# A change to a kernel

A Trainium2 kernel in raw Bass. Each change is traced through the code before it is run; then its result is given, and at the end why.

## The inputs

From the reference program:

~~~python
D_MODEL = 2048
BATCH = 1
SEQ = 256
DEPTH = 2
N_A_LAYERS = DEPTH // 2
N_B_LAYERS = DEPTH - N_A_LAYERS
SSM_WIDTH = D_MODEL // 2
SSM_GROUP = 16
SSM_GROUPS = SSM_WIDTH // SSM_GROUP
SSM_STATE = 64
DT_MIN = 0.001
DT_MAX = 0.1
N_HEADS = 16
HEAD_DIM = 128
N_KV_HEADS = 4
HEADS_PER_KV = N_HEADS // N_KV_HEADS
ATTN_WIDTH = N_HEADS * HEAD_DIM
KV_WIDTH = N_KV_HEADS * HEAD_DIM
N_BRANCH = 3
CMP_BLOCK = 32
CMP_STRIDE = 16
SEL_BLOCK = 64
N_SELECT = 16
WINDOW = 512
Q_BLOCK = 64
B_IN_WIDTH = ATTN_WIDTH * (1 + N_BRANCH) + N_BRANCH * N_HEADS
LN_EPS = 1e-5
DEEPNORM_ALPHA = (2 * DEPTH) ** 0.25
DEEPNORM_BETA = (8 * DEPTH) ** -0.25
MASK_VALUE = -1e30
FORCE_SCORE = 1e6
DEPTH_2 = 1
EPS = 1e-6
CHUNK = 64
A_HEADS = 8
A_DK = 128
A_DV = 128
A_WIDTH = A_HEADS * A_DV
B_QK_HEADS = 4
B_V_HEADS = 8
B_DK = 128
B_DV = 128
B_WIDTH = B_V_HEADS * B_DV
CONV = 4
B_CONV_CH = 2 * B_QK_HEADS * B_DK + B_WIDTH
MIX_WIDTH = A_WIDTH + B_WIDTH
P_HEADS = 8
N_KEYS = 128
P_DKEY = 256
def setup_inputs(seed=0):
    out = dict(first_inputs(seed))
    for name, value in second_inputs(seed + 1).items():
        if name != "x":
            out[name + "_2"] = value
    return out
def setup_inputs(seed=0):
    import zlib
    import numpy as np
    out = dict(_drawn_inputs(seed))
    spreads = {}
    factors = {'a_lam_re': 64.0,
     'a_lam_im': 29.016,
     'a_log_dt': 31.488,
     'a_b_re': 34.808,
     'a_b_im': 36.864,
     'a_c_re': 34.184,
     'a_c_im': 34.304,
     'a_b_glu': 61.037,
     'cmp_pos_k': 64.0,
     'cmp_pos_v': 8.0,
     'hgrn_norm_g_2': 57.886,
     'gdn_norm_g_2': 58.392,
     'final_norm_g_2': 24.596,
     'ffn_norm_g_2': 19.873}
    for name, (base, spread) in spreads.items():
        noise = np.random.default_rng([zlib.crc32(name.encode()), seed]).standard_normal(out[name].shape)
        drawn = base * np.exp(spread * noise) if base else spread * noise
        out[name] = jnp.asarray(drawn.astype(out[name].dtype))
    for name, factor in factors.items():
        out[name] = (out[name] * factor).astype(out[name].dtype)
    return out
~~~

## The kernel

This version passes the check below. Parts that the changes do not touch are left out, as marked.

~~~python
import itertools
from collections import namedtuple
from contextlib import ExitStack
import numpy as np
import concourse.bass as bass
from concourse import mybir
F32 = mybir.dt.float32
F32R = mybir.dt.float32r
BF16 = mybir.dt.bfloat16
U32 = mybir.dt.uint32
ALU = mybir.AluOpType
ACT = mybir.ActivationFunctionType
AX = mybir.AxisListType
P = 128
T = 256
TT = T // P
D = 2048
KC = D // P
PIECES = 4
PIECE = 1024
RAW = 3
SLOTS = 6
BANKS = 3
BANK = 512
E = D // 2
# ... lines 26 to 30 left out
SCALE = float(HD) ** -0.5
# ... lines 32 to 36 left out
CH = 32
NCH = P // CH
BVH, BQH = 8, 4
PH, NKEY, TOPK = 8, 128, 16
# ... lines 41 to 68 left out
WORK0 = LOW0 + SLOTS * PIECE // 2
X_HIGH = SLOTS * PIECE
SMALL_HIGH = X_HIGH + KC * T
ROUNDED = SMALL_HIGH + 1024
KINDS = [[(i, half, kk) for i in order for half in range(2) for kk in range(KC // PIECES)]
         for order in ((0, 1, 2), (2, 1, 0))]
# ... lines 75 to 80 left out
def token_products(w, x, ws, xs):
    return tuple((b, a) for a, b in channel_products(w, x, ws, xs))
Stage = namedtuple("Stage", "sync tensor scalar vector gpsimd last_rows last_squares", defaults=(None,) * 3)
def ring(c):
    return c - PIECES * sum(c >= PIECES * (t + 1) for t in FIRST_TILES)
def place_before(c):
    before = c - SLOTS
# ... lines 88 to 93 left out
    def __call__(self, ins, sem=None):
        sem = self.own if sem is None else sem
# ... lines 96 to 99 left out
class Kernel:
    def __init__(self, nc, ctx, ins, out):
        self.nc, self.ctx, self.ins, self.out, self.part = nc, ctx, ins, out, []
        self.mem = ctx.enter_context(nc.sbuf_tensor("mem", [P, MEM], F32))
        self.rounded = ctx.enter_context(nc.sbuf_tensor("rounded", [P, ROUNDED], F32R))
        self.ps = ctx.enter_context(nc.psum_tensor("ps", [P, 8, BANK], F32))
        self.landed = [self.sem(f"piece_landed_{s}") for s in range(RAW)]
        self.high_done = self.sem("high_done")
        self.low_done = self.sem("low_done")
        self.multiplied = self.sem("multiplied")
        self.bank_free = self.sem("bank_free")
# ... lines 111 to 121 left out
        self.spare = self.at(2 * P - WORK0, 8)
        self.part = []
    def sem(self, name):
        handle = self.nc.alloc_semaphore(name)
        self.part.append(handle)
        return handle
    def owned(self):
        own, self.part = self.part, []
# ... lines 130 to 134 left out
    def clear(self, pool, sems, past):
        pool.wait_ge(self.multiplied, past)
        for s in sems:
            pool.sem_clear(s)
        self.nc.gpsimd.memset(self.spare[:, 7:8], 0.0).then_inc(self.cleared, 1)
# ... lines 140 to 142 left out
    def split_x(self, low, at=0, n=KC * T):
        return self.rounded[:, X_HIGH + at:X_HIGH + at + n], self.at(low, n // 2).bitcast(BF16)
    def split_small(self, low, n, at=0):
# ... lines 146 to 148 left out
    def parts(self, s):
        low = LOW0 + s * PIECE // 2
        return self.rounded[:, s * PIECE:(s + 1) * PIECE], self.mem[:, low:low + PIECE // 2].bitcast(BF16)
# ... lines 152 to 157 left out
    def stream(self, sp, upto, ahead=RAW):
        upto = min(PIECES * upto + ahead, PIECES * AT_EXPERTS + RAW)
        while self.issued < upto:
# ... lines 161 to 166 left out
            if i >= RAW and groups >= 2 and not PIECES * AT_GLU <= i < PIECES * AT_A_OUT:
                with sp.Fori(0, groups) as g:
                    for j in range(RAW):
                        sp.wait_ge(self.low_done, g * RAW + (i + j - RAW + 1))
                        sp.dma_start(self.raw(ring(i + j) % RAW),
                                     src[bass.ds(g * RAW + (i + j + shift), 1)].rearrange("a p n -> (a p) n")
                                     ).then_inc(self.landed[ring(i + j) % RAW], 16)
                self.issued += groups * RAW
            else:
                if i >= RAW:
                    sp.wait_ge(self.low_done, i - RAW + 1)
                sp.dma_start(self.raw(ring(i) % RAW), src[source(i) + shift]).then_inc(self.landed[ring(i) % RAW], 16)
                self.issued += 1
    def high(self, act, c, m=0, per=0):
        r = ring(c)
        act.wait_ge(self.landed[r % RAW], (m * (per // RAW) + (r // RAW + 1)) * 16)
        if c >= SLOTS:
            act.wait_ge(self.multiplied, m * per + (place_before(c) + 1))
        self.nc.scalar.copy(self.parts(r % SLOTS)[0], self.raw(r % RAW)).then_inc(self.high_done, with_skipped(c))
    def low(self, dve, c, m=0, per=0):
        r = ring(c)
        wh, wl = self.parts(r % SLOTS)
        dve.wait_ge(self.high_done, m * per + (c + 1))
        self.nc.vector.tensor_tensor(wl, self.raw(r % RAW), wh.bitcast(F32),
                                     ALU.subtract).then_inc(self.low_done, with_skipped(c))
    def tiles(self, eng, n, body, loop=True):
        groups = n // BANKS if loop else 0
        done = 0
        if groups >= 2:
            with eng.Fori(0, groups) as g:
                for j in range(BANKS):
                    body(g * BANKS + j, j, g)
            done = groups * BANKS
        for j in range(done, n):
            body(j, j, 0)
    def piece_products(self, c, part, bank, act, kind):
        products = channel_products if kind == "channel" else token_products
        for n, (i, half, kk) in enumerate(KINDS[part % 2]):
            kc = part * (KC // PIECES) + kk
            if kind == "channel":
                ws = slice(kk * 256 + half * P, kk * 256 + half * P + P)
                xs = slice(kc * T, (kc + 1) * T)
            else:
                ws = slice(kk * 256, (kk + 1) * 256)
                xs = slice(kc * T + half * P, kc * T + half * P + P)
            a, b = products(self.parts(ring(c) % SLOTS), act, ws, xs)[i]
            mm = self.nc.tensor.matmul(self.ps[:, bank, half * 256:half * 256 + 256], a, b,
                                       start=(part == 0 and n == 0),
                                       stop=(part == PIECES - 1 and n == len(KINDS[0]) - 1), skip_group_check=True)
        return mm
    def piece(self, pe, c, act, kind):
        t, part = divmod(c, PIECES)
        if part == 0:
            pe.wait_ge(self.bank_free, t + 1)
        pe.wait_ge(self.low_done, c + 1)
        self.piece_products(c, part, t % BANKS, act, kind).then_inc(self.multiplied, 1)
    def multiply(self, pe, first, n, act, kind, ready=None):
        def body(t, j, g):
            bank = (first + j) % BANKS
            pe.wait_ge(self.bank_free, g * BANKS + (first + j + 1))
            for part in range(PIECES):
                c = PIECES * (first + j) + part
                if ready is not None:
                    pe.wait_ge(ready, part + 1)
# ... lines 231 to 236 stand in the diff
            kc = part * (KC // PIECES) + kk
            a, b = token_products(self.parts(ring(c) % SLOTS), act, slice(kk * 256, (kk + 1) * 256),
                                  slice(kc * T + tt * P, kc * T + tt * P + P))[i]
            mm = self.nc.tensor.matmul(self.ps[:, bank, 0:256], a, b, start=(part == 0 and n == 0),
                                       stop=(part == PIECES - 1 and n == len(order) - 1))
        return mm
    def split_and_drain(self, eng, first, n, split, emit=None):
        def pieces(c, g):
            for part in range(PIECES):
                split(eng, PIECES * (first + c) + part, g, PIECES * BANKS)
        def drain(t, j, g):
            if emit:
                eng.wait_ge(self.multiplied, g * PIECES * BANKS + PIECES * (first + j + 1))
                emit((first + j) % BANKS, t).then_inc(self.bank_free, 1)
# ... lines 251 to 257 left out
        tt, c = divmod(b, 4)
# ... lines 259 to 269 left out
    def half_row(self, tt, h):
        return slice(tt * D + h * 1024, tt * D + h * 1024 + 1024), slice(h * 1024, h * 1024 + 1024)
# ... lines 272 to 283 left out
class FirstTile:
    def __init__(self, k, index, x, flat, pieces, banks, packed):
        self.k, self.index, self.tile = k, index, FIRST_TILES[index]
        self.packed = k.at(packed, KC * T // 2).bitcast(BF16)
# ... lines 288 to 291 left out
        for part in range(PIECES):
            sp.dma_start(self.pieces[:, part * PIECE:(part + 1) * PIECE],
                         k.ins[name][k.issued + shift]).then_inc(k.first_in, 16)
            k.issued += 1
    def turn(self, pe, src, tt, h):
        k = self.k
        pe.wait_ge(k.normed, 4 * self.index + 2 * tt + h + 1)
        for q in (2 * h, 2 * h + 1):
            if tt:
                pe.wait_ge(k.flattened, 8 * self.index + q + 1)
            for i in range(4):
                at = tt * D + (4 * q + i) * P
                mm = k.nc.tensor.transpose(k.ps[:, self.banks[q], i * P:(i + 1) * P], src[:, at:at + P], k.ident)
            mm.then_inc(k.turned, 1)
    def products(self, pe, tt, part):
# ... lines 307 to 313 stand in the diff
            to = half * 256 + tt * P
            mm = k.nc.tensor.matmul(k.ps[:, self.tile % BANKS, to:to + P], self.pieces[:, w_at:w_at + P],
                                    self.flat[:, x_at:x_at + P], start=(tt == 0 and part == 0 and kk == 0 and half == 0),
                                    stop=(tt == 1 and part == PIECES - 1 and kk == KC // PIECES - 1 and half == 1),
                                    skip_group_check=True)
        if tt:
            mm.then_inc(k.multiplied, 1)
    def flatten(self, act, tt, q):
        k = self.k
        act.wait_ge(k.turned, 8 * self.index + 4 * tt + q + 1)
        k.nc.scalar.copy(k.turned_bank(self.flat, 4 * tt + q),
                         k.ps[:, self.banks[q], :].rearrange("p (c n) -> p c n", n=P)).then_inc(k.flattened, 1)
    def high(self, act, part):
        k, cols = self.k, slice(part * 1024, part * 1024 + 1024)
        act.wait_ge(k.flattened, 8 * self.index + 4 + part + 1)
        k.nc.scalar.copy(self.x[0][:, cols], self.flat[:, cols]).then_inc(k.x_high, 1)
    def low(self, dve, part):
        k, cols = self.k, slice(part * 1024, part * 1024 + 1024)
        dve.wait_ge(k.x_high, PIECES * self.index + part + 1)
        k.nc.vector.tensor_tensor(self.x[1][:, cols], self.flat[:, cols], self.x[0][:, cols].bitcast(F32),
                                  ALU.subtract).then_inc(k.x_low, 1)
    def pack(self, eng, copy, part):
        k, cols = self.k, slice(part * 1024, part * 1024 + 1024)
        eng.wait_ge(k.x_high, PIECES * self.index + part + 1)
        copy(self.packed[:, cols], tops(self.x[0], cols.start, cols.stop)).then_inc(k.x_packed, 1)
    def x_packed(self, pe):
        pe.wait_ge(self.k.x_packed, PIECES * (self.index + 1))
        return (*self.x, self.packed)
    def x_ready(self, pe, part):
        pe.wait_ge(self.k.x_low, PIECES * self.index + part + 1)
class Residual:
    def __init__(self, k, index, first, n, act, x, scale, dst, stats, loads):
        self.index = index
# ... lines 347 to 352 stand in the diff
    def drained(self, j):
        return self.first + j + 1 + BANKS
    def fetch(self, sp, upto):
        for i, (to, name, layer) in enumerate(self.loads):
            self.k.stream(sp, self.first + 2 + 2 * i, ahead=0)
            src = self.k.ins[name]
            sp.dma_start(to, src if layer is None else src[layer]).then_inc(self.rows_in, 16)
        self.k.stream(sp, upto, ahead=0)
    def part(self, pe, part, low, value):
        pe.wait_ge(low, value)
# ... lines 363 to 371 stand in the diff
                    pe.wait_ge(k.low_done, c + 1)
                mm = k.row_products(c, part, self.row_bank(tt), self.act, tt)
                if tt:
                    mm.then_inc(k.multiplied, 1)
# ... lines 376 to 385 stand in the diff
        else:
            dve.wait_ge(k.multiplied, PIECES * (t + 1))
        out = k.nc.vector.scalar_tensor_tensor(
            out=self.dst[:, at:at + 256], in0=self.x[:, at:at + 256], scalar=self.scale,
            in1=k.ps[:, self.row_bank(tt), 0:256], op0=ALU.mult, op1=ALU.add)
        if tt == 0:
            v(out, k.rows_drained)
            dve.wait_ge(self.rows_in, 16 * len(self.loads))
        else:
            out.then_inc(k.bank_free, 1)
            dve.wait_ge(k.bank_free, self.drained(n - 1))
        if self.scale != 1.0:
            to = 6 * n * tt + 6 * (n - 1)
            v(k.nc.vector.bn_stats(self.stats[:, to:to + 6], self.dst[:, at:at + 256]))
    def square(self, a, tt, j):
        at = tt * D + j * 256
        a(self.k.nc.scalar.activation(self.stats[:, 64:320], self.dst[:, at:at + 256], ACT.Square,
# ... lines 403 to 415 stand in the diff
    def first_low(self, dve):
        for c in range(RAW):
            self.k.low(dve, PIECES * self.first + c)
    def high(self, act):
        k, n = self.k, self.n
        a = k.stepper(act, k.astep)
        def squares(j):
            act.wait_ge(k.bank_free, self.drained(j))
            for tt in range(TT):
                self.square(a, tt, j)
        for j in range(n):
            for c in self.pieces(j):
# ... lines 428 to 435 stand in the diff
        v = k.stepper(dve, k.vstep)
        def rows(a, j):
            return a.rearrange("p (a n) -> p a n", a=TT)[:, :, j * 256:(j + 1) * 256]
# ... lines 439 to 445 stand in the diff
                    out=rows(self.dst, j - 1), in0=rows(self.x, j - 1), scalar=self.scale,
                    in1=k.ps[:, t % BANKS, :].rearrange("p (a n) -> p a n", a=TT), op0=ALU.mult,
                    op1=ALU.add).then_inc(k.bank_free, 1)
                if self.scale != 1.0:
                    dve.wait_ge(k.bank_free, self.drained(j - 1))
                    for tt in range(TT):
                        at = 6 * n * tt + 6 * (j - 1)
                        own = tt * D + (j - 1) * 256
                        v(k.nc.vector.bn_stats(self.stats[:, at:at + 6], self.dst[:, own:own + 256]))
MAGIC = float(3 << 22)
TWO_PI = (6.28125, 0.00193500518798828125, 3.0199159819e-07)
STEP = 4
NG = T // STEP
S5_TMP, S5_M0, S5_UZ, S5_COS, S5_SIN, S5_PAR = 0, 2048, 4096, 8192, 10240, 12288
S5_B, S5_B2, S5_BT, S5_CT, S5_XLOW, S5_M1 = 13312, 15360, 17408, 25600, 35840, 33792
S5_GEL, S5_H0, S5_SMALL = 13312, 37888, 38912
LN_G, LN_B, LN_ST = 16384, 18432, 20480
# ... lines 463 to 466 left out
def s5_mixer(k):
    nc, ps, ins = k.nc, k.ps, k.ins
# ... lines 469 to 472 left out
    q = {name: k.at(S5_PAR + 32 * i, 32) for i, name in enumerate(names)}
# ... lines 474 to 479 left out
    for block, of in ((cs1, "c s ns"), (power[0], "cr ci nci"), (power[1], "ar ai nai")):
        for i, name in enumerate(of.split()):
# ... lines 482 to 499 left out
    rows, dst = k.at(8192, 4096), k.at(12288, 4096)
    xs, z_done, g_high, g_low, sig_done, y_done, y_high, y_low = (k.sem(n) for n in (
        "x_rows z_silu g_high g_low sigmoids y_gated y_high y_low").split())
    rows_in, stats = k.sem("ln_rows"), k.at(LN_ST, 48)
    G0, A0, N_GA = PIECES * AT_GLU, PIECES * AT_A_OUT, PIECES * (N_GLU + N_A_OUT)
    half = lambda a, h: a[:, 1024 * h:1024 * h + 1024]
# ... lines 506 to 509 left out
        k.sem(n) for n in ("dt_ready angle_ready trig_ready c_negated cleared b_dense c_dense dense_ready expanded "
                           "bases coefficients").split())
# ... lines 512 to 543 left out
    def scalar(act):
# ... lines 545 to 586 left out
        zero = k.spare[:, 0:1]
# ... lines 588 to 592 left out
        def drain(t):
            act.wait_ge(k.multiplied, PIECES * (t + 1))
            dst, src = uz[:, t * BANK:(t + 1) * BANK], ps[:, t % BANKS, :]
            if t < N_A_IN // 2:
                dst = dst.rearrange("p (b l n) -> p b l n", b=2, l=STEP)
                src = src.rearrange("p (b n l) -> p b l n", b=2, l=STEP)
            nc.scalar.copy(dst, src).then_inc(k.bank_free, 1)
# ... lines 600 to 618 left out
        for h in range(2):
            for s in range(4):
                rows = slice(32 * s, 32 * s + 32)
                dst = mats[h].rearrange("p (n c) -> p n c", c=P)[rows, :, 32 * s:32 * s + 32]
                src = ps[rows, 2 + h, 0:4 * NEAR * 32].rearrange("p (n c) -> p n c", c=32)
                nc.scalar.copy(dst, src).then_inc(m_copied, 1)
# ... lines 625 to 638 left out
        for h in range(2):
            act.wait_ge(y_sum, 2 * h + 2)
            for n in range(2):
                j = 4 * h + 2 * n
                dst = gel[:, j * T:(j + 2) * T].rearrange("p (b n l) -> p b l n", b=2, l=STEP)
                src = ps[:, Y_BANK[h] + n, :].rearrange("p (b l n) -> p b l n", b=2, l=STEP)
                nc.scalar.activation(dst, src, ACT.Gelu_apprx_tanh).then_inc(gelu_done, 1)
# ... lines 646 to 648 left out
        for n in range(N_GLU):
# ... lines 650 to 652 left out
            act.wait_ge(k.multiplied, G0 + 6 + 2 * n)
            for sub in range(4):
                j = 4 * n + sub
                last = nc.scalar.activation(sig[:, j * T:(j + 1) * T],
                                            ps[:, t % BANKS + 3 * (sub // 2), (sub % 2) * T:(sub % 2) * T + T],
# ... lines 658 to 665 left out
        nc.scalar.activation(k.spare[:, 4:6], k.spare[:, 0:2], ACT.Sqrt)
    def tensor(pe):
# ... lines 668 to 679 left out
        def sums(h):
            for j in range(4 * h, 4 * h + 4):
                for c in range(2):
                    for l in range(STEP):
                        for s in range(4):
                            rows = slice(32 * s, 32 * s + 32)
# ... lines 686 to 702 left out
        def direct(h):
            pe.wait_ge(m_ready, 1)
            for j in range(4 * h, 4 * h + 4):
                nc.tensor.matmul(y_at(j), skips[:, j * P:(j + 1) * P], uz[:, j * T:(j + 1) * T],
                                 start=(j % 2 == 0), stop=False, skip_group_check=True)
                for d in range(NEAR):
                    nc.tensor.matmul(y_at(j)[:, d * NG:NEAR * NG], mat(j, d), uz[:, j * T:j * T + (NEAR - d) * NG],
                                     start=False, stop=False, skip_group_check=True)
        def outputs(h, sp):
# ... lines 712 to 714 left out
            for jj in range(4):
                j = 4 * h + jj
                for l in range(STEP):
                    for c in range(2):
                        for s in (2 * sp, 2 * sp + 1):
# ... lines 720 to 722 left out
                            mm = nc.tensor.matmul(y_at(j)[32 * s:32 * s + 32, l * NG + late:(l + 1) * NG],
# ... lines 724 to 726 left out
                                                  skip_group_check=True)
            mm.then_inc(y_sum, 1)
        def gated_piece(piece, t, part, parts, low, glu):
            pe.wait_ge(k.low_done, piece + 1)
            pe.wait_ge(low, 1 + part // 2)
            for i, kk, sub in itertools.product(range(3), range(ECH // PIECES), range(4 if glu else 2)):
                c = part * (ECH // PIECES) + kk
                if glu:
                    out = ps[:, t % BANKS + 3 * (sub // 2), (sub % 2) * T:(sub % 2) * T + T]
                    a, b = channel_products(k.parts(piece % SLOTS), parts,
                                            slice(kk * 512 + sub * P, kk * 512 + sub * P + P),
                                            slice(c * T, (c + 1) * T))[i]
                else:
                    out = ps[:, t % BANKS + 3 * sub, :]
                    a, b = token_products(k.parts(piece % SLOTS), parts, slice(kk * 512, (kk + 1) * 512),
                                          slice(c * T + sub * P, c * T + sub * P + P))[i]
                mm = nc.tensor.matmul(out, a, b, start=(c == 0 and i == 0 and (not glu or sub % 2 == 0)),
                                      stop=(c == ECH - 1 and i == 2 and (not glu or sub % 2 == 1)),
                                      skip_group_check=True)
            mm.then_inc(k.multiplied, 1)
# ... lines 747 to 752 left out
        for c in range(PIECES * N_A_IN):
            if c < PIECES:
                pe.wait_ge(x_low, c + 1)
            k.piece(pe, c, xT, "channel")
            if c in TURN_AFTER:
                turn(TURN_AFTER.index(c))
            if c == PIECES * (N_A_IN - 1) - 1:
                pe.wait_ge(k.bank_free, AT_A_IN + 6 + BANKS)
# ... lines 761 to 765 left out
        pe.wait_ge(k.bank_free, AT_A_IN + N_A_IN + BANKS)
# ... lines 767 to 784 left out
        for sub in range(TT):
            for part in range(PIECES):
                piece = PIECES * t + part
                if sub == 0:
                    pe.wait_ge(k.low_done, piece + 1)
                for i, kk in itertools.product(range(3), range(ECH // PIECES)):
                    c = part * (ECH // PIECES) + kk
                    a, b = token_products(k.parts(piece % SLOTS), yy_parts, slice(kk * 512, (kk + 1) * 512),
                                          slice(c * T + sub * P, c * T + sub * P + P))[i]
                    mm = nc.tensor.matmul(ps[:, t % BANKS + 3 * sub, :], a, b, start=(c == 0 and i == 0),
                                          stop=(c == ECH - 1 and i == 2))
                if sub:
                    mm.then_inc(k.multiplied, 1)
            if sub == 0:
                mm.then_inc(k.rows_done, 1)
    def gpsimd(pool):
        g = k.stepper(pool, k.gstep)
        tt = nc.gpsimd.tensor_tensor
# ... lines 803 to 808 left out
        def double(src, dst):
            g(tt(blocks(p96), blocks(src), wide(of(src, 0), 3), ALU.mult))
            g(tt(q["p3"], of(src, 1), of(src, 1), ALU.mult))
            g(tt(of(dst, 0), of(p96, 0), q["p3"], ALU.subtract))
            return tt(dst[:, 32:96], p96[:, 32:96], p96[:, 32:96], ALU.add)
# ... lines 814 to 827 left out
        order = lambda a: a.rearrange("p (h j s) -> p h s j", j=4, s=4)
        flat = lambda a: a.rearrange("p (h s j) -> p h s j", s=4, j=4)
        g(nc.gpsimd.tensor_copy(flat(q["dec"]), order(q["m4"])), decay)
        g(nc.gpsimd.tensor_copy(flat(level[0]), order(cs4)), coefs)
        for n in range(5):
            g(double(level[n], level[n + 1]), coefs)
    def vector(dve):
        v = k.stepper(dve, k.vstep)
        for _ in range(BANKS):
            v(nc.vector.memset(k.spare[:, 0:4], 0.0), k.bank_free)
        del v.n[id(k.bank_free)]
        tt, ts_, stt = nc.vector.tensor_tensor, nc.vector.tensor_scalar, nc.vector.scalar_tensor_tensor
# ... lines 840 to 843 left out
        def x_low_of(n):
            dve.wait_ge(x_high, n + 1)
            cols = slice(n * 1024, (n + 1) * 1024)
# ... lines 847 to 855 left out
        for part in TWO_PI[1:]:
# ... lines 857 to 928 left out
        def unit(h, sp):
# ... lines 930 to 939 left out
            for c in range(2):
                at = slice(512 * c, 512 * c + 512)
# ... lines 942 to 944 left out
            if u in (1, 2):
                dve.wait_ge(k.multiplied, PIECES * N_A_IN)
# ... lines 947 to 970 left out
        for h in range(2):
            dve.wait_ge(sig_done, 3 * h + 3)
            dve.wait_ge(k.bank_free, AT_GLU + h + 1 + BANKS)
# ... lines 974 to 978 left out
        for n in range(N_A_OUT - 1):
            t = AT_A_OUT + n
            more(4)
            dve.wait_ge(k.multiplied, PIECES * (t + 1))
            for tt_ in range(TT):
                cols = slice(tt_ * D + n * 512, tt_ * D + n * 512 + 512)
                last = stt(out=dst[:, cols], in0=rows[:, cols], scalar=ALPHA,
                           in1=ps[:, t % BANKS + 3 * tt_, :], op0=ALU.mult, op1=ALU.add)
# ... lines 987 to 990 left out
            dve.wait_ge(k.bank_free, t + 1 + BANKS)
            for tt_ in range(TT):
                cols = slice(tt_ * D + n * 512, tt_ * D + n * 512 + 512)
                v(nc.vector.bn_stats(stats[:, 24 * tt_ + 6 * n:24 * tt_ + 6 * n + 6], dst[:, cols]))
    def last_rows(dve, v, tt_):
        n = N_A_OUT - 1
        t = AT_A_OUT + n
        cols = slice(tt_ * D + n * 512, tt_ * D + n * 512 + 512)
        if tt_ == 0:
            dve.wait_ge(k.rows_done, 1)
        else:
            dve.wait_ge(k.multiplied, PIECES * (t + 1))
        out = nc.vector.scalar_tensor_tensor(out=dst[:, cols], in0=rows[:, cols], scalar=ALPHA,
                                             in1=ps[:, t % BANKS + 3 * tt_, :], op0=ALU.mult, op1=ALU.add)
# ... lines 1005 to 1007 left out
        else:
            out.then_inc(k.bank_free, 1)
            dve.wait_ge(k.bank_free, t + 1 + BANKS)
        v(nc.vector.bn_stats(stats[:, 24 * tt_ + 6 * n:24 * tt_ + 6 * n + 6], dst[:, cols]))
# ... lines 1012 to 1024 left out
def small_product(k, x, w, n, width, out, tt):
    for c in range(KC):
        mm = k.nc.tensor.matmul(out[:, tt * width:tt * width + n], x[:, c * T + tt * P:c * T + tt * P + P],
                                w[:, c * n:(c + 1) * n], start=(c == 0), stop=(c == KC - 1))
# ... lines 1029 to 1031 left out
def attention(k, before):
    nc, ps = k.nc, k.ps
# ... lines 1034 to 1036 left out
    first, n_pieces = PIECES * AT_KV, PIECES * N_ATT
# ... lines 1038 to 1071 left out
        tt, h = STEPS[i]
# ... lines 1073 to 1076 left out
        at = (tile + g // 2) * BANK + kb * 256 + (g % 2) * HD
# ... lines 1078 to 1083 left out
    def sync(sp):
# ... lines 1085 to 1087 left out
        sp.wait_ge(k.multiplied, PIECES * AT_KV)
# ... lines 1089 to 1094 left out
    def tensor(pe):
        at = [PIECES]
# ... lines 1097 to 1100 left out
                use = hT if n < 2 * PIECES or kind(n) == "token" else (*hT, tile.packed)
# ... lines 1102 to 1131 left out
        def outputs(i):
# ... lines 1133 to 1136 left out
            bank = ps[:, 6 + i % 2, :]
# ... lines 1138 to 1145 left out
        def turn_rows(b, j):
            for c in range(2):
                for tt in range(TT):
                    to = (2 * j + c) * T + tt * P
# ... lines 1150 to 1154 left out
        for part in range(PIECES - 1):
# ... lines 1156 to 1161 left out
        for part in range(PIECES):
# ... lines 1163 to 1225 left out
    def scalar(act):
        a = k.stepper(act, k.astep)
        at = [PIECES]
        def drain(s):
            act.wait_ge(k.multiplied, first + PIECES * (s + 1))
            if s < N_KV + 8:
                to = (KV + s * BANK) if s < N_KV else QT + (s - N_KV) * BANK
            else:
                m, b = divmod(s - N_KV - 8, 3)
                to = Z + (8 * b + m) * BANK
            nc.scalar.copy(k.at(to, BANK), ps[:, (AT_KV + s) % BANKS, :]).then_inc(k.bank_free, 1)
# ... lines 1237 to 1260 left out
        def scale(i):
# ... lines 1262 to 1284 left out
        for part in range(PIECES):
# ... lines 1286 to 1305 left out
        for p in range(AT_STEP[0], n_pieces + 1):
            upto(p)
            if p in (AT_STEP[0] + 1, AT_STEP[0] + 2):
                tt = p - AT_STEP[0] - 1
                act.wait_ge(c_raised, tt + 1)
                nc.scalar.activation(ce[:, tt * 240:(tt + 1) * 240], ce[:, tt * 240:(tt + 1) * 240], ACT.Exp,
                                     scale=SCALE).then_inc(c_exp, 1)
# ... lines 1313 to 1323 left out
        def y_high(j):
            act.wait_ge(full, j + 1)
            act.wait_ge(k.multiplied, first + n_pieces - 3 + j // 2)
# ... lines 1327 to 1338 left out
        at = [PIECES]
# ... lines 1340 to 1403 left out
        for tt in range(TT):
# ... lines 1405 to 1411 left out
        for part in range(PIECES):
# ... lines 1413 to 1483 left out
def second_mixers(k, before):
    nc, ps = k.nc, k.ps
# ... lines 1486 to 1493 left out
    first, n_pieces = PIECES * AT_IN2, PIECES * N_IN2
# ... lines 1495 to 1509 left out
    half = lambda a, f: a[:, f * 1024:(f + 1) * 1024]
# ... lines 1511 to 1544 left out
    squared, mean, root, gated, full, split = (k.sem("gn_" + n) for n in
# ... lines 1546 to 1566 left out
    def tensor(pe):
        at = [PIECES]
# ... lines 1569 to 1572 left out
                use = xT if n < 2 * PIECES or kind(n) == "token" else (*xT, tile.packed)
# ... lines 1574 to 1577 left out
        def turn(n):
            b, tt = divmod(n, 2)
            bank = 4 + n if n < 4 else 3
# ... lines 1581 to 1605 left out
        for part in range(PIECES):
# ... lines 1607 to 1611 left out
        for part in range(PIECES):
# ... lines 1613 to 1639 left out
        for tt in range(TT):
# ... lines 1641 to 1656 left out
        for lv in range(1, NL):
            for f in range(2):
# ... lines 1659 to 1662 left out
                for n in range(8):
                    to = f * 1024 + n * P
                    mm = nc.tensor.matmul(block_of(4, n), cm[:, to:to + P], um[:, to:to + P], start=True, stop=True)
                mm.then_inc(q_sum, 1)
                if lv > 1:
                    if lv == 2:
                        pe.wait_ge(qk_read, TT)
                    for n in range(8):
                        to = f * 1024 + n * P
# ... lines 1672 to 1676 left out
                for n in range(8):
                    to = f * 1024 + n * P
# ... lines 1679 to 1710 left out
        for tt in range(TT):
            for c in range(NCH):
                for h in range(AH):
                    to = h * T + tt * P + c * CH
# ... lines 1715 to 1729 left out
        for cc in range(HG_CH):
# ... lines 1731 to 1747 left out
            if cc:
                for h, (b, cols) in enumerate(outs):
                    to = h * T + cc * CH
# ... lines 1751 to 1754 left out
        def turn_mix(i):
# ... lines 1756 to 1760 left out
            for c in range(2):
                for tt in range(TT):
                    kc = 2 * b + c
# ... lines 1764 to 1779 left out
    def scalar(act):
        a = k.stepper(act, k.astep)
        at = [PIECES]
        def drain(s):
            act.wait_ge(k.multiplied, first + PIECES * (s + 1))
            bank = ps[:, (AT_IN2 + s) % BANKS, :]
# ... lines 1786 to 1793 left out
            else:
                dst = z[1 if s < 24 else 0].rearrange("p (t n) -> p t n", t=TT)
# ... lines 1796 to 1824 left out
        def square(tt, h):
            own = k.half_row(tt, h)[0]
            act.wait_ge(h2_ready, 2 * tt + h + 1)
            a(nc.scalar.activation(xn[:, own], h2[:, own], ACT.Square,
                                   accum_out=row_sums[:, 2 * tt + h:2 * tt + h + 1]), rows_summed)
# ... lines 1830 to 1845 left out
        for part in range(PIECES):
            tile.high(act, part)
            upto(part + 1)
        for part in range(PIECES):
# ... lines 1850 to 1868 left out
        a(nc.scalar.activation(nm, nm, ACT.Exp, scale=-1.0), d_exp)
# ... lines 1870 to 1941 left out
        def squares(i, tt):
            for h in range(8):
                to, o = tt * D + i * 1024 + h * P, 16 * i + 8 * tt + h
                a(nc.scalar.activation(sq[:, h * P:(h + 1) * P], mix[:, to:to + P], ACT.Square,
                                       accum_out=nst[:, o:o + 1]), squared)
# ... lines 1947 to 1959 left out
        for tt in range(TT):
# ... lines 1961 to 1970 left out
        def mix_high(i):
            b = MIX_TURN[i]
            act.wait_ge(full, i + 1)
            act.wait_ge(k.multiplied, first + n_pieces - 3 + b // 2)
# ... lines 1975 to 1985 left out
        part = k.at(W_BETA, T)
# ... lines 1987 to 1996 left out
    def vector(dve):
        v = k.stepper(dve, k.vstep)
        tt_, ts_, stt = nc.vector.tensor_tensor, nc.vector.tensor_scalar, nc.vector.scalar_tensor_tensor
        at = [PIECES]
# ... lines 2001 to 2049 left out
        for part in range(PIECES):
# ... lines 2051 to 2128 left out
        for tt in range(TT):
# ... lines 2130 to 2193 left out
        for tt in range(TT):
# ... lines 2195 to 2226 left out
        for tt in range(TT):
# ... lines 2228 to 2242 left out
        def gate(i, tt, at=0, n=1024):
            own = mix[:, tt * D + i * 1024 + at:tt * D + i * 1024 + at + n]
            v(tt_(own, own, z[i][:, tt * 1024 + at:tt * 1024 + at + n], ALU.mult), gated)
        for cc in range(HG_CH - 1):
# ... lines 2247 to 2259 left out
            if cc == 0:
                dve.wait_ge(squared, 16)
# ... lines 2262 to 2266 left out
        for tt in range(TT):
            rooted(1, tt)
            upto(AT_CHUNKS + CHUNK_GAP * HG_CH + tt)
        dve.wait_ge(squared, 32)
# ... lines 2271 to 2278 left out
        for tt in range(TT):
# ... lines 2280 to 2325 left out
def peer(k, before):
    nc, ps = k.nc, k.ps
# ... lines 2328 to 2333 left out
    fin_in, fin_squared, fin_mean, fin_root, fin_recip, fin_scaled, out_first, out_second, out_stored = (
        k.sem("fin_" + n) for n in "rows squares means roots reciprocals scaled first second stored".split())
# ... lines 2336 to 2342 left out
    at = lambda i, n=512: k.at(TOPS + 512 * i, n)
# ... lines 2344 to 2368 left out
    WITH_UP = PAIRS - LEAD
# ... lines 2370 to 2373 left out
    LAST_BANK = (3, 1, 2, 0, 4, 5, 6, 7)
# ... lines 2375 to 2401 left out
    def sync(sp):
        def load(c, tile, part, m=0, looped=False):
            sp.wait_ge(k.low_done, m * PER + (c - RAW + 1))
# ... lines 2405 to 2419 left out
        sp.wait_ge(k.bank_free, AT_WQ + BANKS)
# ... lines 2421 to 2427 left out
        sp.dma_start(k.out[:, 0:D], final[:, 0:D]).then_inc(out_stored, 16)
        sp.wait_ge(out_second, 2)
        sp.wait_ge(out_first, 2)
        sp.dma_start(k.out[:, D:2 * D], final[:, D:2 * D]).then_inc(out_stored, 16)
        sp.wait_ge(out_stored, 16 * TT)
    def tensor(pe):
        def scores(h):
            pe.wait_ge(k.bank_free, AT_WQ + h + 1 + BANKS)
            if h >= 5:
                pe.wait_ge(copied, h - 4)
            for tt in range(TT):
                for c in (2 * h, 2 * h + 1):
                    to = tt * 256 + (c % 2) * P
# ... lines 2441 to 2443 left out
        def up_piece(c, part, bank, m=0, looped=False, early=False):
            pe.wait_ge(k.low_done, m * PER + (c + 1))
            for n, (i, half, kk) in enumerate(KINDS[part % 2]):
                kc = part * (KC // PIECES) + kk
# ... lines 2448 to 2455 left out
            mm.then_inc(k.multiplied, 1)
# ... lines 2457 to 2495 left out
        def down(j, m, looped):
# ... lines 2497 to 2501 left out
            for block, part in itertools.product(blocks, range(PIECES)):
                c = v_piece(j, part)
                pe.wait_ge(k.low_done, m * PER + (c + 1))
                for tt in range(TT) if block is None else (block,):
# ... lines 2506 to 2511 left out
                    bank = 4 + n % 4 if j < WITH_UP else LAST_BANK[2 * part + tt]
                    for i, half in itertools.product((0, 1, 2) if tt == 0 else (2, 1, 0), range(2)):
# ... lines 2514 to 2518 left out
                        mm = nc.tensor.matmul(ps[:, bank, :], a, b,
# ... lines 2520 to 2522 left out
                                              skip_group_check=True)
                    mm.then_inc(k.multiplied if tt else y_full, 1)
# ... lines 2525 to 2532 left out
        for part in range(PIECES - 1):
# ... lines 2534 to 2537 left out
        for part in range(PIECES):
# ... lines 2539 to 2555 left out
        piece = 0
# ... lines 2557 to 2562 left out
    def scalar(act):
# ... lines 2564 to 2572 left out
        def spread_half(i, f):
            n_half = TT * PH // 2
            of = (top_f.rearrange("p (n a j) -> p n a j", a=2, j=TOPK)[:, :, 1, :], r3(steps16))[i]
            to = spread_values[i].rearrange("p (n j i) -> p n j i", j=TOPK, i=TOPK)
            own = slice(f * n_half, (f + 1) * n_half)
            nc.scalar.copy(to[:, own], of[:, own].unsqueeze(3).to_broadcast([P, n_half, TOPK, TOPK])).then_inc(spread, 1)
        def gelu(c, bank, m=0):
            act.wait_ge(k.multiplied, m * PER + (c + 1))
            nc.scalar.activation(ps[:, bank, :], ps[:, bank, :], ACT.Gelu).then_inc(gelu_done, 1)
        def held_gelu(i):
            gelu(u_piece(STORED + i, PIECES - 1), HELD_BANK[i])
        def row(n):
# ... lines 2585 to 2590 left out
            nc.scalar.activation(rows[b][:, PER_GROUP * P - P:], dist[n % 2], ACT.Relu, bias=gt[:, t:t + 1],
                                 scale=-2.0).then_inc(last_row, 1)
# ... lines 2593 to 2597 left out
        def top(j, part, m):
            c = v_piece(j, part)
            act.wait_ge(g_low, BODY * (UNROLLED - 1) + 4)
            act.wait_ge(k.landed[c % RAW], (m * (PER // RAW) + (ring(c) // RAW + 1)) * 16)
            act.wait_ge(k.multiplied, m * PER + (c - SLOTS + 1))
            nc.scalar.copy(v_tops[c % SLOTS], k.raw(c % RAW))
        def step(j, m, looped):
# ... lines 2605 to 2607 left out
            if looped or j >= 2:
                act.wait_ge(k.multiplied, m * PER + (v_piece(j - 2, PIECES - 1) + 1))
# ... lines 2610 to 2625 left out
        for tt in range(TT):
# ... lines 2627 to 2634 left out
        for part in range(PIECES):
# ... lines 2636 to 2638 left out
        for h in range(PH):
# ... lines 2640 to 2646 left out
            act.wait_ge(k.multiplied, PIECES * (AT_WQ + h + 1))
            nc.scalar.copy(qry[:, h * BANK:(h + 1) * BANK], ps[:, (AT_WQ + h) % BANKS, :]).then_inc(k.bank_free, 1)
# ... lines 2649 to 2653 left out
        for j in range(STORED):
            high(PIECES)
            act.wait_ge(k.multiplied, u_piece(j, PIECES - 1) + 1)
# ... lines 2657 to 2659 left out
            if j == 2:
                act.wait_ge(indexed, 2)
                for to, of in zip(marks, (k.iota[:, 0:TOPK], starts)):
                    nc.scalar.copy(r3(to), of.unsqueeze(2).to_broadcast([P, TOPK, TOPK])).then_inc(spread, 1)
# ... lines 2664 to 2668 left out
        piece = 0
# ... lines 2670 to 2686 left out
        for tt in range(TT):
            for part in range(PIECES):
                act.wait_ge(y_free, 8 * WITH_UP + PIECES * tt + part + 1)
                to = tt * D + part * BANK
                a(nc.scalar.activation(k.at(FIN_SQ, BANK), y[:, to:to + BANK], ACT.Square,
                                       accum_out=fin[:, 4 * tt + part:4 * tt + part + 1]), fin_squared)
                if tt and part == 0:
                    act.wait_ge(fin_recip, 1)
                    act.wait_ge(fin_scaled, PIECES)
                    nc.scalar.mul(final[:, 0:D], final[:, 0:D], fin[:, 14:15]).then_inc(out_second, 1)
# ... lines 2697 to 2700 left out
        nc.scalar.mul(final[:, D:D + LEFT], final[:, D:D + LEFT], fin[:, 15:16]).then_inc(out_second, 1)
    def vector(dve):
# ... lines 2703 to 2716 left out
        for tt in range(TT):
# ... lines 2718 to 2729 left out
        for part in range(PIECES):
# ... lines 2731 to 2764 left out
        half = n_rows // 2
# ... lines 2766 to 2799 left out
        for i, dst in enumerate((e2t, e1t, gt)):
# ... lines 2801 to 2831 left out
        def collect_last(tt, part):
            n = 8 * WITH_UP + PIECES * tt + part
            if tt:
                dve.wait_ge(k.multiplied, v_piece(PAIRS - 1, part) + 1)
# ... lines 2836 to 2855 left out
        def collect(j, m, looped, part):
            for tt in range(TT):
                n = 8 * min(j, WITH_UP) + 2 * part + tt
                bank = 4 + n % 4 if j < WITH_UP else LAST_BANK[2 * part + tt]
                if tt:
                    dve.wait_ge(k.multiplied, m * PER + (v_piece(j, part) + 1))
# ... lines 2862 to 2889 left out
        for part in range(PIECES):
# ... lines 2891 to 2894 left out
        for part in range(1, PIECES):
# ... lines 2896 to 2899 left out
        at = slice(D + 3 * BANK, 2 * D)
# ... lines 2901 to 2914 left out
    first = s5_mixer(k)
# ... lines 2916 to 2963 left out
def host_arrays(v):
    f = np.float32
    v = {name: np.asarray(a) for name, a in v.items()}
    def tiles(w, width):
        kk, n = w.shape
# ... lines 2969 to 3047 left out
~~~

## The check

Each version is built for the chip and then run in the instruction-level simulator with its race detector on. The run must end, and the outputs must be finite and agree with the reference within bounds. A version can fail by a data race, a semaphore race, a deadlock, NaN or inf, wrong values, a read of memory that it has not written, or a refusal by the build. The simulator fills memory that was never written with NaN and refuses most reads of bytes that still belong to an earlier tile.

## Change 1, to the kernel above

~~~diff
--- before.py
+++ after.py
@@ -231,6 +231,15 @@
                 pe.wait_ge(self.low_done, g * PIECES * BANKS + (c + 1))
                 self.piece_products(c, part, bank, act, kind).then_inc(self.multiplied, 1)
         self.tiles(pe, n, body)
+    def half_products(self, c, part, bank, act, tt):
+        order = [(i, kk) for i, half, kk in KINDS[part % 2] if half == tt]
+        for n, (i, kk) in enumerate(order):
+            kc = part * (KC // PIECES) + kk
+            a, b = token_products(self.parts(ring(c) % SLOTS), act, slice(kk * 256, (kk + 1) * 256),
+                                  slice(kc * T + tt * P, kc * T + tt * P + P))[i]
+            mm = self.nc.tensor.matmul(self.ps[:, bank, tt * 256:tt * 256 + 256], a, b, start=False,
+                                       stop=(part == PIECES - 1 and n == len(order) - 1), skip_group_check=True)
+        return mm
     def row_products(self, c, part, bank, act, tt):
         order = [(i, kk) for i, half, kk in KINDS[part % 2] if half == tt]
         for n, (i, kk) in enumerate(order):
@@ -307,7 +316,7 @@
         k = self.k
         if tt == 0 and part == 0:
             pe.wait_ge(k.first_in, 16 * PIECES * (self.index + 1))
-            pe.wait_ge(k.bank_free, self.tile + 1)
+            pe.wait_ge(k.bank_free, self.tile + BANKS)
         pe.wait_ge(k.flattened, 8 * self.index + 4 * tt + part + 1)
         for kk, half in itertools.product(range(KC // PIECES), range(2)):
             w_at, x_at = part * PIECE + kk * 256 + half * P, (part * (KC // PIECES) + kk) * T + tt * P
@@ -347,6 +356,7 @@
         self.k, self.first, self.n, self.act, self.x, self.scale, self.dst = k, first, n, act, x, scale, dst
         self.stats, self.loads = stats, loads
         self.rows_in, self.squared = k.sem(f"rows_in_{first}"), k.sem(f"squared_{first}")
+        self.half_done, self.half_drained = k.sem(f"half_done_{first}"), k.sem(f"half_drained_{first}")
     def pieces(self, j):
         at = PIECES * (self.first + j)
         return range(at + (0 if j else RAW), at + PIECES)
@@ -363,9 +373,20 @@
         self.k.piece(pe, PIECES * self.first + part, self.act, "token")
     def multiply(self, pe):
         k, t = self.k, self.first + self.n - 1
-        k.multiply(pe, self.first + 1, self.n - 2, self.act, "token")
+        k.multiply(pe, self.first + 1, self.n - 3, self.act, "token")
+        for part in range(2):
+            k.piece(pe, PIECES * (t - 1) + part, self.act, "token")
         for tt in range(TT):
-            pe.wait_ge(k.bank_free, t + 1 + 2 * tt)
+            for part in range(2, PIECES):
+                c = PIECES * (t - 1) + part
+                if tt == 0:
+                    pe.wait_ge(k.low_done, c + 1)
+                mm = k.half_products(c, part, (t - 1) % BANKS, self.act, tt)
+                if tt:
+                    mm.then_inc(k.multiplied, 1)
+            if tt == 0:
+                mm.then_inc(self.half_done, 1)
+            pe.wait_ge(k.bank_free, t + 1 + tt)
             for part in range(PIECES):
                 c = PIECES * t + part
                 if tt == 0:
@@ -376,10 +397,23 @@
             if tt == 0:
                 mm.then_inc(k.rows_done, 1)
     def row_bank(self, tt):
-        return (self.first + self.n - 1 + 2 * tt) % BANKS
+        return (self.first + self.n - 1 + tt) % BANKS
     def last_rows(self, dve, v, tt):
         k, n = self.k, self.n
         t = self.first + n - 1
+        at = tt * D + (n - 2) * 256
+        if tt == 0:
+            dve.wait_ge(self.half_done, 1)
+        else:
+            dve.wait_ge(k.multiplied, PIECES * t)
+        v(k.nc.vector.scalar_tensor_tensor(
+            out=self.dst[:, at:at + 256], in0=self.x[:, at:at + 256], scalar=self.scale,
+            in1=k.ps[:, (t - 1) % BANKS, tt * 256:tt * 256 + 256], op0=ALU.mult, op1=ALU.add), self.half_drained)
+        if tt:
+            v(k.nc.vector.memset(k.spare[:, 0:1], 0.0), k.bank_free)
+        if self.scale != 1.0:
+            to = 6 * n * tt + 6 * (n - 2)
+            v(k.nc.vector.bn_stats(self.stats[:, to:to + 6], self.dst[:, at:at + 256]))
         at = tt * D + (n - 1) * 256
         if tt == 0:
             dve.wait_ge(k.rows_done, self.index)
@@ -403,13 +437,15 @@
                                       accum_out=self.stats[:, self.n * tt + j:self.n * tt + j + 1]), self.squared)
     def last_squares(self, act, a, tt):
         k = self.k
+        act.wait_ge(self.half_drained, tt + 1)
+        self.square(a, tt, self.n - 2)
         if tt == 0:
             act.wait_ge(k.rows_drained, self.index)
         else:
             act.wait_ge(k.bank_free, self.drained(self.n - 1))
         self.square(a, tt, self.n - 1)
     def all_squared(self, dve, tt):
-        dve.wait_ge(self.squared, TT * (self.n - 1) + tt + 1)
+        dve.wait_ge(self.squared, TT * (self.n - 2 + tt + 1))
     def first_high(self, act):
         for c in range(RAW):
             self.k.high(act, PIECES * self.first + c)
@@ -428,8 +464,6 @@
                 k.high(act, c)
             if self.scale == 1.0 and j >= 2:
                 squares(j - 2)
-        if self.scale == 1.0:
-            squares(n - 2)
         k.nc.scalar.activation(k.spare[:, 4:6], k.spare[:, 0:2], ACT.Sqrt)
     def low(self, dve):
         k, n = self.k, self.n
@@ -439,7 +473,7 @@
         for j in range(n):
             for c in self.pieces(j):
                 k.low(dve, c)
-            if j:
+            if 0 < j < n - 1:
                 t = self.first + j - 1
                 dve.wait_ge(k.multiplied, PIECES * (t + 1))
                 k.nc.vector.scalar_tensor_tensor(
~~~

### Trace

1. The diff, hunk by hunk.
 - `half_products` is added. It writes `ps[:, bank, tt*256:tt*256+256]` with `start=False`.
 - `FirstTile.products` waits for `bank_free` at `tile + BANKS` instead of `tile + 1`.
 - `Residual.__init__` adds semaphores `half_done` and `half_drained`.
 - `Residual.multiply` runs `n - 3` whole tiles, then parts 0 and 1 of tile t-1. For each tt it then runs parts 2 and 3 of tile t-1, followed by tile t's row products. The second `bank_free` wait becomes t+2.
 - `row_bank(1)` moves from (t+2)%3 to (t+1)%3.
 - `last_rows` drains half tt of tile t-1. For tt=1 a memset of `k.spare[:, 0:1]` raises `bank_free`.
 - `last_squares`, `all_squared`, `high` and `low` move tile t-1's squares and drain out of the main loop.

2. Tile coverage, taking n = 8 (D/256) and first = F, so t = F+7. Tile F is done by `part`. `k.multiply(pe, F+1, 5, ...)` covers F+1 to F+5, then t-1 = F+6, then t = F+7. Every tile is covered once. In `tiles`, 5//3 = 1 group, so there is no hardware loop and the bodies are unrolled with g=0, which gives the same values.

3. Does `start=False` throughout `half_products` accumulate correctly? `self.piece` with part 0 has `start` at n=0, which clears the bits of the whole bank (t-1)%3. Parts 0 and 1 then write both column halves, so every bit is set by the time parts 2 and 3 add. For each tt, `order` keeps the 12 (i, kk) entries of its half, and 12+12 = 24 matches `KINDS`. The token slices equal those in `piece_products`. Values are right.

4. `bank_free` accounting. It starts at 3, so a value v means v-3 tiles are drained. `k.piece` for t-1, part 0, waits for t, meaning tile t-4 and all before it are drained, as its bank needs. Row bank 0 is t%3 and waits t+1, so t-3 is drained. Row bank 1 is (t+1)%3, which tile t-2 used; it waits t+2, so tiles through t-2 are drained. The DVE loop now drains when `0 < j < n - 1`; its last trip j=6 drains F+5 = t-2. Supply matches demand.

5. Could holding parts 2 and 3 of t-1 deadlock the six slots? `multiplied` passes 4t-2 only when the tt=1 half runs. Piece 4t+3 needs the place of piece 4t-3, so it waits for `multiplied` 4t-2. Piece 4t-3 is part 1 of tile t-1 and is already finished. The live pieces 4t-2 to 4t+3 number exactly six, and `ring` moves only across first tiles. No cycle appears here.

6. The next first tile is t+1, with bank (t+1)%3, which is now row bank 1. `bank_free >= tile + BANKS` = t+4 requires tile t drained. That increment comes from DVE's `last_rows(1)`, whose waits on PE are all for earlier PE work. The move is protected and adds no cycle. The transpose banks `self.banks` are set in lines left out.

7. DVE counts in `last_rows`. For tt=1 the wait `multiplied >= 4t` is met by parts 2 and 3 of the second half. The memset gives t+3, the final `out` gives t+4, and `drained(n-1)` = F+7+1+3 = t+4. The stepper's body is left out, so its own wait on `bank_free` cannot be checked.

8. Squares. The loop now stops at `squares(5)` for j=7, giving 12 increments. `last_squares(0)` adds two for 14, and `last_squares(1)` two more for 16. `all_squared` asks for 2*(6+tt+1) = 14, then 16. The statistics columns n-2 and n-1 are distinct. For bn_stats, offsets 6n·tt+36 and 6n·tt+42 are distinct too.

9. Memset of `k.spare[:, 0:1]` against ACT's `activation(k.spare[:, 4:6], k.spare[:, 0:2], ACT.Sqrt)`. ACT issues that read before `last_squares(0)`. With scale 1.0, if the DVE calls `all_squared(0)` between its two `last_rows`, ACT's later increments order the read first. The callers are left out, so this is a lesser doubt that the printed lines neither close nor prove.

10. Who else touches bank (t-1)%3 while its halves are split? The PE order is: half 0 (columns 0:256) with `mm.then_inc(self.half_done, 1)`, tile t rows tt=0 in bank t%3, then half 1 (columns 256:512) of bank (t-1)%3. DVE does `dve.wait_ge(self.half_done, 1)` and then reads `ps[:, (t - 1) % BANKS, 0:256]` on all partitions. Does anything make PE's half 1 wait for that read?

11. The PE waits between the two are listed. `bank_free` t+1 is satisfied by earlier drains. `low_done` up to 4t+4 is raised by DVE's `low` for tile t's pieces, which stands in the j=7 trip before `last_rows` begins. Half 1 takes no `low_done` wait, because of `if tt == 0`. `half_drained` is waited on by ACT, in `last_squares`, but never by PE. So no PE wait follows from the DVE read of half 0, and the pair is unordered.

12. Does disjointness of columns save it? The Trainium skill's PSUM page says TensorE writes and VectorE reads on one bank and quadrant collide even on disjoint columns, and that guarding must be by bank and quadrant. Both accesses span all four quadrants. The 48 row matmuls in between usually leave DVE time to finish, but that is a delay, not an order. The old `row_bank` kept the two row halves in separate banks, which this new split of t-1 does not do.

13. The mirror pair: DVE reads half 1 after `multiplied >= 4t`, while PE writes row bank 1, (t+1)%3, a different bank. DVE's read of t%3 runs beside PE writes in (t-1)%3 and (t+1)%3. These close by bank.

14. Weighing: counts, slots and accumulation agree. The first fault to be met is expected to be the unordered PE write of half 1 against the DVE read of half 0 in bank (t-1)%3. It exists on every schedule as a missing order, though actual overlap in time would be rare, so a pass remains possible if bank conflicts count only when they overlap. The `spare` memset ranks second, also as a race. The forecast is a data race by PSUM bank.

Verdict before the run: it fails with a data race (chance of passing: 42 in 100).

### Result

The version failed with a data race.

~~~text
PsumBankConflict: PSUM bank conflict (core 0): PE WRITE(ps) and the earlier DVE READ(ps) both use PSUM bank 1, partitions 0-31, and nothing orders them: the earlier instruction is DVE instruction #739 and engine PE is only synchronized with DVE instructions through #738.
Prior Instruction I-33983 : DVE TensorScalarPtr wait:S[half_done_58]>=1 out=[dt.float32@mem_set+26768:[[45776, 128], [1, 256]]] in=[dt.float32@mem_set+8336:[[45776, 128], [1, 256]], 1.4142135623730951, dt.float32@ps_set+512:[[4096, 128], [1, 256]]] op0=AluOpType.mult reverse0=False op1=AluOpType.add reverse1=False apply_transpose=False is_tensor_scalar_addr=False is_scalar_tensor_tensor=True is_tensor_tensor_scan=False negate_second_output=False  update:S[half_drained_58]++1
Current Instruction I-9878 :  PE Matmult out=[dt.float32@ps_set+768:[[4096, 128], [1, 256]]] in=[dt.float32r@rounded_set+2048:[[11264, 128], [1, 256]], dt.float32r@rounded_set+8320:[[11264, 128], [1, 128]]] start_tensor_calc=False stop_tensor_calc=False tile_size=(128, 128) tile_position=(0, 0) 
~~~

## Trying a fix

Steps 10 to 12 found this: DVE #739, counted by `half_drained_58`, reads columns 0:256 of bank 1 (`ps_set+512`), while PE writes columns 256:512 (`ps_set+768`) in `half_products`, synchronized only through #738. The second half must wait for `half_drained` to reach 1.

~~~diff
--- before.py
+++ after.py
@@ -378,4 +378,6 @@
             k.piece(pe, PIECES * (t - 1) + part, self.act, "token")
         for tt in range(TT):
+            if tt:
+                pe.wait_ge(self.half_drained, 1)
             for part in range(2, PIECES):
                 c = PIECES * (t - 1) + part
~~~

The wait puts the DVE read before every PE write of the second half. That read needs only `half_done` and earlier pieces; piece 4t+3 needs `multiplied` at 4t-2, already reached, so no cycle shows in printed code. The second `half_drained` increment follows `multiplied` at 4t and therefore the PE wait. The `spare` memset against the Sqrt read, and the left-out callers, remain the risk of a hidden second fault; a pass is more likely. Chance of passing: 80 in 100.

The patched version passed the check.

The pass confirms that the added `half_drained` wait removes the reported conflict; the patched version was not run on a chip. It cures the fault and keeps the split, giving up the overlap of DVE's half 0 read with PE's second half.

## Why change 1 failed

The deciding rule is on the Trainium skill's PSUM page: two engines on one bank and quadrant conflict even on disjoint columns. Before the change `low` drained tile t-1 in one instruction after `multiplied` reached 4t, when PE had finished both halves, and the bank's next writer waited on `bank_free`.

On a chip an overlap would raise a collision error and corrupt the read. Forty-eight matmuls stand between, so how often they overlap is not run.

The trace in hindsight. The forecast was right. Steps 10 to 12 decided it and they hold. Recounted: 12 matmuls per half and part, 48 between the halves, squares 14 then 16, and `bank_free` t+4 after the last drain. Step 7 left the stepper's body open and step 6 left `self.banks` open, both resting on omitted lines. Step 9's doubt, the memset of `k.spare[:, 0:1]` against ACT's read, is unchanged in the patched version, which passed, so it is no fault under this check; the lines that would order the pair are not printed.

To carry over. When a PSUM tile's drain is split so that one half is read before the other is finished, check that the producer waits for that read before writing anything more in the same bank and quadrant, because disjoint columns do not separate them.
